# A change to a kernel

A Trainium2 kernel in raw Bass. Each change is traced through the code before it is run; then its result is given, and at the end why.

## The inputs

From the reference program:

~~~python
D_MODEL = 1024
BATCH = 1
SEQ = 1024
DEPTH = 1
HEAD_DIM = 64
A_GROUPS = ((128, 1), (512, 4), (2048, 16))
A_HEADS = 4
A_QKV_COLS = len(A_GROUPS) * 3 * A_HEADS * HEAD_DIM
A_OUT = A_HEADS * HEAD_DIM
B_Q_HEADS = 8
B_KV_HEADS = 2
B_GROUP = B_Q_HEADS // B_KV_HEADS
B_WINDOW = 128
B_Q_COLS = B_Q_HEADS * HEAD_DIM
B_KV_COLS = B_KV_HEADS * HEAD_DIM
M_HEADS = 4
M_HEAD_DIM = 128
M_Q_COLS = M_HEADS * M_HEAD_DIM
MEM_LEN = 256
IN_SPLITS = (A_QKV_COLS,
             A_QKV_COLS + B_Q_COLS,
             A_QKV_COLS + B_Q_COLS + B_KV_COLS,
             A_QKV_COLS + B_Q_COLS + 2 * B_KV_COLS)
IN_COLS = IN_SPLITS[-1] + M_Q_COLS
N_BRANCH = 3
D_FF = 2816
CONV_WIDTH = 3
ROPE_THETA = 500000.0
ROPE_DIM_FRAC = 4
BLOCK = 128
EPS = 1e-6
kernel_name = 'hybrid_dilated_swa_memory_convffn'
_drawn_inputs = setup_inputs
def setup_inputs(seed: int = 0) -> dict:
    key = jax.random.key(seed)
    ks = jax.random.split(key, 32)
    f32 = jnp.float32
    L = DEPTH
    def w(k, shape, fan_in):
        return jax.random.normal(k, shape, f32) * (fan_in ** -0.5)
    def gain(k, shape):
        return 1.0 + 0.02 * jax.random.normal(k, shape, f32)
    positions = (jax.random.randint(ks[2], (BATCH, 1), 0, 1024, dtype=jnp.int32)
                 + jnp.arange(SEQ, dtype=jnp.int32)[None, :])
    return {
        'x': jax.random.normal(ks[0], (BATCH, SEQ, D_MODEL), f32),
        'mem': jax.random.normal(ks[1], (BATCH, MEM_LEN, D_MODEL), f32),
        'positions': positions,
        'attn_norm': gain(ks[3], (L, D_MODEL)),
        'w_in': w(ks[4], (L, D_MODEL, IN_COLS), D_MODEL),
        'a_q_norm': gain(ks[5], (L, len(A_GROUPS), HEAD_DIM)),
        'a_k_norm': gain(ks[6], (L, len(A_GROUPS), HEAD_DIM)),
        'b_q_norm': gain(ks[7], (L, HEAD_DIM)),
        'b_k_norm': gain(ks[8], (L, HEAD_DIM)),
        'b_sinks': jax.random.normal(ks[9], (L, B_Q_HEADS), f32),
        'mem_norm': gain(ks[10], (L, D_MODEL)),
        'w_mem_kv': w(ks[11], (L, D_MODEL, 2 * M_Q_COLS), D_MODEL),
        'm_q_norm': gain(ks[12], (L, M_HEAD_DIM)),
        'm_k_norm': gain(ks[13], (L, M_HEAD_DIM)),
        'w_o_a': w(ks[14], (L, A_OUT, D_MODEL), A_OUT),
        'w_o_b': w(ks[15], (L, B_Q_COLS, D_MODEL), B_Q_COLS),
        'w_o_m': w(ks[16], (L, M_Q_COLS, D_MODEL), M_Q_COLS),
        'w_gate': w(ks[17], (L, D_MODEL, N_BRANCH * D_MODEL), D_MODEL),
        'b_gate': 0.01 * jax.random.normal(ks[18], (L, N_BRANCH * D_MODEL), f32),
        'w_out': w(ks[19], (L, D_MODEL, D_MODEL), D_MODEL),
        'ffn_norm': gain(ks[20], (L, D_MODEL)),
        'w_up': w(ks[21], (L, D_MODEL, 2 * D_FF), D_MODEL),
        'conv_w': w(ks[22], (L, CONV_WIDTH, 2 * D_FF), CONV_WIDTH),
        'conv_b': 0.01 * jax.random.normal(ks[23], (L, 2 * D_FF), f32),
        'w_down': w(ks[24], (L, D_FF, D_MODEL), D_FF),
    }
def setup_inputs(seed=0):
    import zlib
    import numpy as np
    out = dict(_drawn_inputs(seed))
    spreads = {}
    factors = {'attn_norm': 8.0,
     'a_q_norm': 8.0,
     'a_k_norm': 8.0,
     'b_q_norm': 8.0,
     'b_k_norm': 8.0,
     'b_sinks': 55.203,
     'mem_norm': 8.0,
     'm_q_norm': 8.0,
     'm_k_norm': 8.0,
     'b_gate': 33.767,
     'ffn_norm': 10.677,
     'conv_b': 20.917}
    for name, (base, spread) in spreads.items():
        noise = np.random.default_rng([zlib.crc32(name.encode()), seed]).standard_normal(out[name].shape)
        drawn = base * np.exp(spread * noise) if base else spread * noise
        out[name] = jnp.asarray(drawn.astype(out[name].dtype))
    for name, factor in factors.items():
        out[name] = (out[name] * factor).astype(out[name].dtype)
    return out
~~~

## The kernel

This version passes the check below. Parts that the changes do not touch are left out, as marked.

~~~python
import math
from collections import namedtuple
from contextlib import ExitStack
import concourse.bass as bass
import numpy as np
from concourse import mybir
F32 = mybir.dt.float32
F32R = mybir.dt.float32r
I32 = mybir.dt.int32
ALU = mybir.AluOpType
ACT = mybir.ActivationFunctionType
AX = mybir.AxisListType
P = 128
EPS = 1e-6
MASKED = 1e30
START_MIN = 3e38
ROPE_THETA = 500000.0
ROT = 16
HALF = ROT // 2
STAGES = [
# ... lines 21 to 29 left out
KIND = [STAGES[s][0] for s, _ in JOBS]
# ... lines 31 to 102 left out
for _j in range(NJ + LAG + 1):
    _pairs = [n for n, (j, _) in enumerate(PAIRS) if j == _j - LAG]
# ... lines 105 to 116 left out
def parts(j):
# ... lines 118 to 126 left out
    total = sum(cost[p] for p, _ in order)
    steps, run, k = [], 0, 0
    for part, slice_ in order:
        run += cost[part]
        ended = []
        while k < 8 and 8 * run >= (k + 1) * total:
            ended.append(k)
            k += 1
# ... lines 135 to 141 stand in the diff
    last = "b" if KIND[j] in B_BEHIND else "a"
    done = []
    for part, k, ended in parts(j):
        done += [8 * (JOBS[j][0] + 1) + k] if part == last else []
        if step in ended:
            return done
        if ended:
            done = []
# ... lines 150 to 153 left out
def layer(nc, x, mem, positions, attn_norm, w_in, a_q_norm, a_k_norm, b_q_norm, b_k_norm, b_sinks,
          mem_norm, w_mem_kv, m_q_norm, m_k_norm, w_o_a, w_o_b, w_o_m, w_gate, b_gate, w_out,
          ffn_norm, w_up, conv_w, conv_b, w_down, out):
    S, D = x.shape[1], x.shape[2]
# ... lines 158 to 164 left out
    with ExitStack() as whole:
        def sb(name, shape, dt=F32, ctx=whole):
            return ctx.enter_context(nc.sbuf_tensor(name, shape, dt))
        def sem(name):
            return whole.enter_context(nc.semaphore(name))
        ps = whole.enter_context(nc.psum_tensor("ps", [P, 8, 512], F32))
        act_hi = sb("act_hi", [P, NK, S], F32R)
        act_lo = sb("act_lo", [P, NK, S], F32R)
        ident = sb("ident", [P, P])
        ident_ready = sem("ident_ready")
# ... lines 175 to 191 left out
        input_projections(nc, x_t, mem_t, positions, attn_norm, w_in, a_q_norm, a_k_norm, b_q_norm,
                          b_k_norm, b_sinks, mem_norm, w_mem_kv, m_q_norm, m_k_norm, w_gate, w_raw, first_gate,
                          first_gate_in, stats_dram, factor_dram, ps, act_hi, act_lo, ident, ident_ready, half_power, attn_out,
                          mem_parts, gathered_odd)
        with ExitStack() as middle:
# ... lines 197 to 221 left out
            ffn = feed_forward(nc, sem, w_up, w_down, out_t, ps, act_hi, act_lo, attn_out, attn_lo, staging, taps, ffn_area,
                               late_slot, f_hi, f_lo, t_all, s1_odd, f_in, edge, blocks)
            gates_and_outputs(nc, x_t, w_gate, b_gate, w_o_a, w_o_b, w_o_m, w_out, ffn_norm, conv_w, conv_b, w_up, ps,
                              act_hi, act_lo, ident, half_power, attn_out, attn_hi, attn_lo, first_gate, first_gate_in,
# ... lines 226 to 238 left out
def input_projections(nc, x_t, mem_t, positions, attn_norm, w_in, a_q_norm, a_k_norm, b_q_norm, b_k_norm,
                      b_sinks, mem_norm, w_mem_kv, m_q_norm, m_k_norm, w_gate, w_raw, first_gate, first_gate_in, stats_dram, factor_dram, ps, act_hi, act_lo,
                      ident, ident_ready, half_power, attn_out, mem_parts, gathered_odd):
    NK, S = act_hi.shape[1], act_hi.shape[2]
    NX = 10
    inv_d = 1.0 / (NK * P)
    with ExitStack() as ctx:
        def sb(name, shape, dt=F32):
            return ctx.enter_context(nc.sbuf_tensor(name, shape, dt))
        def sem(name):
            return ctx.enter_context(nc.semaphore(name))
# ... lines 250 to 256 left out
        rope_cos = sb("rope_cos", [P, 3, 8, ROT])
        rope_sin = sb("rope_sin", [P, 3, 8, ROT])
# ... lines 259 to 270 left out
        prob = sb("prob", [P, 4, 2, 256])
        prob_t = sb("prob_t", [P, 2, 2, 2, P])
        square = sb("square", [P, 640])
        qk = sb("qk", [P, 2, 640])
        rope_a = sb("rope_a", [P, 10, ROT])
        rope_b = sb("rope_b", [P, 10, ROT])
        head_ss = sb("head_ss", [P, 2, 10])
        head_rstd = sb("head_rstd", [P, 2, 10])
        small = sb("small", [P, 2, 20])
        parity = sb("parity", [P, 2])
        pos_i = sb("pos_i", [P, 3, 8], I32)
# ... lines 282 to 287 stand in the diff
        x_in = [sem(f"x_in{n}") for n in range(6)]
        pos_in, const_in = sem("pos_in"), sem("const_in")
        masks_built = sem("masks_built")
# ... lines 291 to 297 stand in the diff
        proj_done, sq_done, ss_done, rstd_done, normed, roped = (
            sem(n) for n in ("proj_done", "sq_done", "ss_done", "rstd_done", "normed", "roped"))
        v_done, turned, q_done, k_done = (sem(n) for n in ("v_done", "turned", "q_done", "k_done"))
        scored, min_done, exp_done, prob_done, prob_turned, prob_copied, pv_done, o_done, sink_gap, sink_exp = (
            sem(n) for n in ("scored", "min_done", "exp_done", "prob_done", "prob_turned", "prob_copied",
                             "pv_done", "o_done", "sink_gap", "sink_exp"))
        stats_out, stats_in, shift_ready, shift_exp, factors_ready, factors_out, factor_used = (
            sem(n) for n in ("stats_out", "stats_in", "shift_ready", "shift_exp", "factors_ready",
# ... lines 306 to 310 left out
        PB, TQ, SC, PT, OB = 2, 3, 4, 6, 7
        def proj_a(j):
            return ps[:, j % 2, :]
        proj_b = ps[:, PB, 0:256]
        def x_half(n, h):
            return ps[:, (SC + h, PT + h)[n % 2] if n < 4 else TQ, :]
        scores = ps[:, SC:SC + 2, :].rearrange("p e (u n) -> p u e n", u=2)
        prob_turn = ps[:, PT, :].rearrange("p (e b n) -> p e b n", e=2, b=2)
# ... lines 319 to 335 left out
            return attn_out[:, (first - 4) // 2, 512 * (first % 2):512 * (first % 2 + pieces)]
        def x_parts(n):
            if n < 8:
                return act_hi[:, :, n * P:(n + 1) * P], act_lo[:, :, n * P:(n + 1) * P]
            return tuple(mem_parts[:, p + n - 8, :].rearrange("p (k n) -> p k n", n=P) for p in (2, 0))
        def x_split(eng, n):
            even = sum(x_low_on_pool(m) for m in range(n))
            if even:
# ... lines 344 to 350 stand in the diff
            eng.tensor_tensor(lo, x_slot[n].rearrange("p (k n) -> p k n", n=P), hi.bitcast(F32), ALU.subtract
                              ).then_inc(x_lo_pool if x_low_on_pool(n) else x_lo_dve, 1)
        def w_split(eng, n):
            on_pool, on_dve = low_count(n)
            eng.wait_ge(w_lo_pool, on_pool)
            if on_dve:
                eng.wait_ge(w_lo_dve, on_dve)
        def w_low(eng, n):
            na, nb = STAGES[n // 8][4:6]
            eng.wait_ge(w_hi_done, n + 1)
            eng.tensor_tensor(w_lo[:, n % 8, 0:na + nb], raw(n)[:, 0:na + nb],
                              w_hi[:, n % 8, 0:na + nb].bitcast(F32), ALU.subtract
                              ).then_inc(w_lo_pool if low_on_pool(n) else w_lo_dve, 1)
# ... lines 364 to 381 left out
        def count_b(n):
            return sum(KIND[j] == "B" for j, _ in PAIRS[:n])
        def count_bm(n):
            return sum(KIND[j] != "A" for j, _ in PAIRS[:n])
        def prob_of(n, u):
            return prob[:, 2 * (n % 2) + u, :, :]
# ... lines 388 to 396 left out
        def _(sp):
            def load_x(n):
                sp.dma_start(x_slot[n], x_t[n] if n < 8 else mem_t[n - 8]).then_inc(x_in[X_GROUP[n]], 16)
            def load_slice(n):
                kind, _, _, col, na, nb, _ = STAGES[n // 8]
                src = w_mem_kv if kind in ("memk", "memv") else w_in
                k = n % 8
                if raw_before(n) is not None:
# ... lines 405 to 418 stand in the diff
                                     (384, b_q_norm[0]), (448, b_k_norm[0]), (512, m_q_norm[0]), (640, m_k_norm[0])):
                        sp.dma_start(gains[:, off:off + src.shape[0]], src.partition_broadcast(P)).then_inc(const_in, 16)
                    sp.dma_start(neg_sink[:, :], b_sinks[0].partition_broadcast(P)).then_inc(const_in, 16)
# ... lines 422 to 434 stand in the diff
            load_constants()
            for n in range(4, 8):
                load_x(n)
            def reorder_stats():
                sp.wait_ge(exp_done, 2 * pairs_before(last_job_of[3] + 1))
                sp.dma_start(stats_dram[0].rearrange("(t p) c -> p t c", p=P), stats[:, 0]).then_inc(stats_out, 16)
                for b in range(2):
                    sp.dma_start(stats_dram[1].rearrange("(b i r) c -> b i r c", b=2, r=4)[b],
# ... lines 443 to 458 left out
            for n in range(8, 8 * len(STAGES)):
# ... lines 460 to 473 left out
                load_slice(n)
            for q in (4, 5):
                load_factors(q)
            w_split(sp, 8 * len(STAGES) - 1)
            sp.dma_start(first_gate, w_gate[0].rearrange("(k p) n -> p k n", p=P)[:, :, 0:P]).then_inc(first_gate_in, 16)
        @block.gpsimd
        def _(pool):
            chain = [0]
            def link(ins):
# ... lines 483 to 501 stand in the diff
                link(pool.tensor_scalar(row_rstd[:, n:n + 1], row_sums[:, n:n + 1], inv_d, EPS, ALU.mult, ALU.add))
                pool.tensor_tensor(row_rstd[:, n:n + 1], row_rstd[:, n:n + 1], half_power[:, 0:1],
                                   ALU.pow).then_inc(x_rstd, 1)
            def norm_and_rope(j):
                s, t = JOBS[j]
                kind, order, g = STAGES[s][:3]
                if kind not in QK_KINDS:
# ... lines 509 to 512 left out
                link(pool.tensor_scalar(head_rstd[:, i % 2, 0:nh], head_ss[:, i % 2, 0:nh], 1.0 / dh, EPS,
                                        ALU.mult, ALU.add))
# ... lines 515 to 522 left out
                for h0, h1, off in parts:
                    ins = pool.tensor_tensor(buf[:, h0:h1, :], buf[:, h0:h1, :],
                                             gains[:, off:off + dh].unsqueeze(1).to_broadcast([P, h1 - h0, dh]), ALU.mult)
# ... lines 526 to 530 left out
                if kind == "A" and g == 0 and t == 0:
                    pool.wait_ge(rope_ready, 1)
                cos = rope_cos[:, order, t, :].unsqueeze(1).to_broadcast([P, nh, ROT])
                sin = rope_sin[:, order, t, :].unsqueeze(1)
                link(pool.tensor_tensor(rope_a[:, 0:nh, :], buf[:, :, 0:ROT], cos, ALU.mult))
                link(pool.tensor_tensor(rope_b[:, 0:nh, 0:HALF], buf[:, :, HALF:ROT],
                                        sin[:, :, 0:HALF].to_broadcast([P, nh, HALF]), ALU.mult))
                link(pool.tensor_tensor(rope_b[:, 0:nh, HALF:ROT], buf[:, :, 0:HALF],
                                        sin[:, :, HALF:ROT].to_broadcast([P, nh, HALF]), ALU.mult))
                pool.tensor_tensor(buf[:, :, 0:ROT], rope_a[:, 0:nh, :], rope_b[:, 0:nh, :],
                                   ALU.add).then_inc(roped, 1)
            def gather_low(j):
                gather_from(pool, j)
# ... lines 544 to 552 stand in the diff
            for j in range(NJ + LAG + 1):
                if 0 <= j - 1 < NJ:
# ... lines 555 to 562 stand in the diff
                    gather_low(j + 1)
        @block.scalar
        def _(act):
            def x_high(n):
                act.wait_ge(x_gained, 2 * n + 2)
                if n == 8:
                    x_split(act, 4)
                act.activation(x_parts(n)[0], x_slot[n].rearrange("p (k n) -> p k n", n=P), ACT.Copy).then_inc(x_hi, 1)
            chain = [0]
            def link(ins):
                chain[0] += 1
                ins.then_inc(act_chain, 1)
                act.wait_ge(act_chain, chain[0])
            def x_square(n):
                act.wait_ge(x_in[X_GROUP[n]], 16 * X_GROUP.count(X_GROUP[n]))
# ... lines 578 to 586 stand in the diff
                if n >= 8:
                    act.wait_ge(w_used, n - 7)
                act.activation(w_hi[:, n % 8, 0:na + nb], raw(n)[:, 0:na + nb], ACT.Copy).then_inc(w_hi_done, 1)
            def squares(j):
                kind = KIND[j]
                act.wait_ge(proj_done, j + 1)
                if kind in QK_KINDS:
                    i = count(QK_KINDS, j)
# ... lines 595 to 614 left out
            def copy_q(j):
# ... lines 616 to 623 left out
                scale = -(1.0 / math.sqrt(128 if kind == "M" else 64))
                act.activation(q_ring[:, j % RQ, 0:nb, :], ps[:, TQ, :].rearrange("p (b n) -> p b n", n=P)[:, 0:nb, :],
                               ACT.Copy, scale=scale).then_inc(q_done, 1)
            def exps(n):
# ... lines 628 to 630 left out
                for u in range(2):
# ... lines 632 to 634 left out
                    for e in range(2):
                        low, total = unit_stats(n, u, e)
                        src = scores[:, u, e, :] if kind == "M" else prob_of(n, u)[:, e, c0:256]
                        ins = act.activation(prob_of(n, u)[:, e, c0:256], src, ACT.Exp, bias=low, scale=-1.0, accum_out=total)
                        if e == 0:
                            link(ins)
                    ins.then_inc(exp_done, 1)
                if kind == "B":
                    act.wait_ge(sink_gap, count_b(n) + 1)
                    act.activation(small[:, n % 2, 8:12], small[:, n % 2, 8:12], ACT.Exp).then_inc(sink_exp, 1)
            def copy_probs(n, u):
                c0 = 0 if has_prev(PAIRS[n][0]) else 1
                act.wait_ge(prob_turned, 2 * n + u + 1)
# ... lines 648 to 661 stand in the diff
            x_square(3)
            for j in range(NJ + LAG + 1):
                if 0 <= j - 1 < NJ:
                    squares(j - 1)
                for n in released(j - 1, 7):
                    cast_slice(n)
# ... lines 668 to 674 stand in the diff
                    if k in step_slices(j):
                        n = steps_before(j) + step_slices(j).index(k)
                        at(copy_probs, n - 1, 0)
                        at(exps, n)
                    if k in second_turns(j):
                        at(copy_probs, steps_before(j) + second_turns(j)[k] - 1, 1)
                    if j == 1 and k in (1, 5):
                        x_high(2 if k == 1 else 3)
# ... lines 683 to 692 left out
        def _(dve):
            chain = [0]
            def link(ins):
                chain[0] += 1
                ins.then_inc(dve_chain, 1)
                dve.wait_ge(dve_chain, chain[0])
            def x_scale(n):
                dve.wait_ge(x_rstd, n + 1)
                dve.tensor_scalar(x_slot[n], x_slot[n], row_rstd[:, n:n + 1], None, ALU.mult).then_inc(x_scaled, 1)
            def x_gain(n, h):
                dve.wait_ge(x_turned, 2 * n + h + 1)
                if n == 0:
                    dve.wait_ge(gain_ready, 1)
# ... lines 706 to 753 stand in the diff
                    return
                i = count(QK_KINDS, j)
                nh, dh = {"memk": (4, 128), "A": (8, 64), "B": (10, 64), "M": (4, 128)}[kind]
                dve.wait_ge(sq_done, i + 1)
                if i >= 2:
                    dve.wait_ge(rstd_done, i - 1)
                dve.tensor_reduce(head_ss[:, i % 2, 0:nh], square[:, 0:nh * dh].rearrange("p (h d) -> p h d", d=dh),
                                  AX.X, ALU.add).then_inc(ss_done, 1)
            def normalise(j):
# ... lines 763 to 774 left out
                if kind == "B":
                    dve.wait_ge(v_done, count(V_KINDS, j + 1))
                    link(dve.tensor_tensor(buf[:, 0:ha, :].rearrange("p (u e) d -> p e u d", e=2),
                                           proj_a(j).rearrange("p (e u d) -> p e u d", e=2, d=dh),
                                           head_rstd[:, i % 2, 0:ha].rearrange("p (e u) -> p e u", e=2).unsqueeze(3)
                                           .to_broadcast([P, 2, 4, dh]), ALU.mult))
                else:
                    ins = dve.tensor_tensor(buf[:, 0:ha, :], proj_a(j).rearrange("p (h d) -> p h d", d=dh), rstd[:, 0:ha, :], ALU.mult)
                if kind == "B":
                    ins = dve.tensor_tensor(buf[:, ha:nh, :], proj_b[:, 0:P].rearrange("p (h d) -> p h d", d=dh),
                                            rstd[:, ha:nh, :], ALU.mult)
# ... lines 786 to 788 left out
            def copy_k(j):
# ... lines 790 to 795 left out
                bank = ps[:, TQ, :].rearrange("p (b n) -> p b n", n=P)
# ... lines 797 to 805 left out
            def minima(n):
# ... lines 807 to 812 left out
                if kind == "M":
                    dve.tensor_reduce(small[:, n % 2, 0:4].rearrange("p (u e) -> p u e", u=2), scores, AX.X, ALU.min
# ... lines 815 to 819 left out
                for u in range(2):
                    for e in range(2):
                        low, _ = unit_stats(n, u, e)
# ... lines 823 to 836 left out
            def divide(n):
# ... lines 838 to 847 left out
                for u in range(2):
                    for e in range(2):
                        i = 16 + 2 * u + e
                        ins = dve.tensor_scalar(prob_of(n, u)[:, e, c0:256], prob_of(n, u)[:, e, c0:256],
                                                small[:, n % 2, i:i + 1], None, ALU.mult)
# ... lines 853 to 855 left out
            def copy_out(n):
# ... lines 857 to 860 left out
                dve.tensor_copy(attn_out[:, rows[0]:rows[1], t * P:(t + 1) * P],
                                ps[:, OB, 0:P * (rows[1] - rows[0])].rearrange("p (u n) -> p u n", n=P)).then_inc(o_done, 1)
            def merge_factors():
# ... lines 864 to 879 left out
                for g in range(3):
                    link(dve.tensor_tensor(f[:, g], e[:, g], sums[g], ALU.mult))
# ... lines 882 to 884 left out
                for g in range(3):
                    ins = dve.tensor_tensor(f[:, g], e[:, g], total, ALU.mult)
# ... lines 887 to 889 left out
            def merge_use(m):
# ... lines 891 to 894 left out
                if g == 0:
                    dve.tensor_tensor(dst, rows, dst, ALU.mult).then_inc(factor_used, 1)
                    dve.wait_ge(factor_used, m + 1)
                    return
                src = attn_out[:, 2 * g + pair, :]
                if g == 1:
                    src = src.rearrange("p (r b i) -> p b i r", r=4, b=2)[:, half]
                    rows, dst = (a.rearrange("p (i r) -> p i r", r=4) for a in (rows, dst))
                else:
                    src = src.rearrange("p (t i) -> p i t", t=8)[:, half * 64:(half + 1) * 64]
                    rows, dst = (a.rearrange("p (i t) -> p i t", t=8) for a in (rows, dst))
                dve.tensor_tensor(src, rows, src, ALU.mult).then_inc(factor_used, 1)
# ... lines 907 to 937 stand in the diff
                    x_gain(j + 2, 0)
                if 0 <= j - 1 < NJ and 0 not in step_slices(j):
                    normalise(j - 1)
                for k in range(8):
                    if k in step_slices(j):
                        n = steps_before(j) + step_slices(j).index(k)
                        at(minima, n)
                        at(copy_out, n - 2)
# ... lines 946 to 948 left out
                        kind = KIND[j - LAG] if j - LAG < NJ else None
                        if kind in ("B", "M") and k == step + DIVIDE_BEHIND[kind]:
                            at(divide, steps_before(j) + step_slices(j).index(step))
                    if k == 0 and 0 in step_slices(j) and 0 <= j - 1 < NJ:
                        normalise(j - 1)
                    if k == 3 and j == 1:
                        for h in range(2):
# ... lines 956 to 963 stand in the diff
                        x_scale(j + 3)
                    if 0 <= j - 1 < NJ and k == turn_at(j - 1)[KIND[j - 1] == "B"]:
                        copy_k(j - 1)
                    for n in released(j, k) if k < 7 else []:
                        w_low(dve, n)
                if j == merge_from:
                    merge_factors()
# ... lines 971 to 976 stand in the diff
                pe.wait_ge(x_scaled, n + 1)
                if n == 1:
                    pe.wait_ge(gain_ready, 1)
                elif n in (2, 3):
                    pe.wait_ge(x_gained, 2 * n - 4 + h + 1)
                elif n >= 4 and h == 0:
                    bank_free(n - 3, 0)
                elif n >= 4:
                    pe.wait_ge(x_gained, 2 * n + 1)
                for k in range(4):
                    ins = pe.transpose(x_half(n, h)[:, k * P:(k + 1) * P], x_slot[n][:, (4 * h + k) * P:(4 * h + k + 1) * P],
                                       ident[:])
# ... lines 989 to 994 stand in the diff
                n = 8 * s + k
                if part == "a" and k == 0:
                    if kind in ("memk", "memv"):
                        x_split(pe, NX - 1 + t)
                    elif s == 0:
                        x_split(pe, t + 1)
                    if strided(j):
# ... lines 1002 to 1033 left out
            def turn(j, batch):
# ... lines 1035 to 1042 left out
                bank = ps[:, TQ, :].rearrange("p (b n) -> p b n", n=P)
                buf = qk[:, i % 2, :]
                if kind == "B" and batch == 1:
                    ins = pe.transpose(bank[:, 0, :], buf[:, 512:640], ident[:])
                else:
                    for b in range(4):
                        ins = pe.transpose(bank[:, b, :], buf[:, b * P:(b + 1) * P], ident[:])
# ... lines 1050 to 1078 left out
            def turn_probs(n, u):
# ... lines 1080 to 1086 left out
                for e in range(2):
                    for b in range(0 if has_prev(j) else 1, 2):
                        ins = pe.transpose(prob_turn[:, e, b, :], prob_of(n, u)[:, e, b * P:(b + 1) * P], ident[:])
                ins.then_inc(prob_turned, 1)
            def weigh_values(n):
# ... lines 1092 to 1099 left out
                for u in range(2):
                    for e in range(2):
                        for b in range(first, 2):
                            if kind == "M":
                                h = 2 * u + e
                                value = v_mem[:, b, h * P:(h + 1) * P]
                                dst = ps[:, OB, h * P:(h + 1) * P]
                            else:
                                c = 64 * (2 * u + e if kind == "A" else e)
                                value = v_ring[:, (j - 1 + b) % RK, c:c + 64]
                                dst = ps[64 * e:64 * e + 64, OB, u * P:(u + 1) * P]
# ... lines 1111 to 1180 left out
def gates_and_outputs(nc, x_t, w_gate, b_gate, w_o_a, w_o_b, w_o_m, w_out, ffn_norm, conv_w, conv_b, w_up, ps,
                      act_hi, act_lo, ident, half_power, attn_out, attn_hi, attn_lo, first_gate, first_gate_in,
# ... lines 1183 to 1189 left out
    HALF = [slice(0, 512), slice(512, 1024)]
    with ExitStack() as ctx:
        def sem(name):
            return ctx.enter_context(nc.semaphore(name))
# ... lines 1194 to 1210 left out
        def turned(t):
            return ps[:, 4 + 2 * (t % 2):6 + 2 * (t % 2), :].rearrange("p b n -> p (b n)")
# ... lines 1213 to 1242 left out
        def gate_bank(p, i):
            return ps[:, gate_product(p, i) % 8, :]
# ... lines 1245 to 1260 left out
        def _(sp):
# ... lines 1262 to 1299 left out
            with nc.allow_non_contiguous_dma(reason="one bias or gain per partition"):
# ... lines 1301 to 1361 left out
        def _(act):
# ... lines 1363 to 1500 left out
            act.activation(taps[:].rearrange("p j n -> p (j n)"), ps[:, 0, 0:4 * TAPS], ACT.Copy).then_inc(edge.taps_ready, 1)
            ffn.scalar(act)
        @block.gpsimd
        def _(pool):
# ... lines 1505 to 1559 left out
            for t in range(NT):
# ... lines 1561 to 1565 left out
                pool.tensor_scalar(rstd[:, t:t + 1], sums[:, t:t + 1], 1.0 / D, EPS, ALU.mult, ALU.add).then_inc(x1_rs, 1)
# ... lines 1567 to 1576 left out
        def _(dve):
# ... lines 1578 to 1689 left out
            def weigh(f, b, half):
# ... lines 1691 to 1697 left out
                dve.tensor_tensor(dst, ps[:, 4 + at % 4, :], gate[:, GATE_AT[b], HALF[half]], ALU.mult).then_inc(weighed, 1)
# ... lines 1699 to 1711 left out
            def gained(t):
# ... lines 1713 to 1715 left out
                dve.tensor_tensor(ffn.transposed(t), turned(t).rearrange("p (k n) -> p k n", n=P),
                                  gain.unsqueeze(2).to_broadcast([P, NK, P]), ALU.mult).then_inc(x1_gained, 1)
# ... lines 1718 to 1720 left out
            for n, (t, half) in enumerate(SUMS):
# ... lines 1722 to 1725 left out
                dve.tensor_tensor(dst, ps[:, n % 4, :], dst, ALU.add).then_inc(x1_done, 1)
# ... lines 1727 to 1733 left out
                dve.tensor_scalar(staged[:, t % 2, :], x1[:, t, :], rstd[:, t:t + 1], None, ALU.mult).then_inc(x1_scaled, 1)
# ... lines 1735 to 1737 left out
        def _(pe):
# ... lines 1739 to 1787 left out
            for f in range(NK):
                for b in range(BR):
# ... lines 1790 to 1794 left out
                    for half in range(2):
# ... lines 1796 to 1800 left out
                        for i in range(tiles):
                            for m, (w, a) in enumerate(((o_hi, attn_hi), (o_hi, attn_lo), (o_lo, attn_hi))):
                                ins = pe.matmul(ps[:, 4 + at % 4, :], w[:, i0 + i, :], a[:, t0 + i, HALF[half]],
                                                start=(i == 0 and m == 0), stop=(i == tiles - 1 and m == 2))
                        ins.then_inc(out_summed, 1)
            def turn(t):
# ... lines 1807 to 1809 left out
                for k in range(NK):
                    ins = pe.transpose(turned(t)[:, k * P:(k + 1) * P], staged[:, t % 2, k * P:(k + 1) * P], ident[:])
                ins.then_inc(x1_turned, 1)
            def share(n, k):
                t, half = SUMS[n]
                slot = WO_SLOT[half * NK + k]
                for i, (a, w) in enumerate(((act_hi, 0), (act_hi, 1), (act_lo, 0))):
                    ins = pe.matmul(ps[:, n % 4, :], a[:, k, t * P:(t + 1) * P], wo[:, slot, w, :],
# ... lines 1818 to 1838 left out
            for j in range(4):
                ins = pe.transpose(ps[:, 0, j * TAPS:(j + 1) * TAPS], taps_raw[:, j, :], ident[0:TAPS, 0:TAPS])
# ... lines 1841 to 1847 left out
def feed_forward(nc, sem, w_up, w_down, out_t, ps, act_hi, act_lo, attn_out, attn_lo, staging, taps, ffn_area, late_slot,
                 f_hi, f_lo, t_all, s1_odd, f_in, edge, blocks):
    NK, S, NT = act_hi.shape[1], act_hi.shape[2], 8
    FT = w_down.shape[1] // P
    H = S // 2
    HALF = [slice(0, H), slice(H, S)]
# ... lines 1854 to 1900 left out
    def bank(p, i):
        return ps[:, bank_of(p, i), :]
# ... lines 1903 to 1912 left out
        if part in PARTS:
# ... lines 1914 to 2060 left out
    def t_sums(dve, t):
        x2, x1 = transposed(t), transposed(t - 4)
        own = attn_out[:, t, :].rearrange("p (k n) -> p k n", n=P)
# ... lines 2064 to 2067 left out
        dve.tensor_tensor(own[:, 4:NK], x2[:, 4:NK], x2[:, 0:4], ALU.subtract).then_inc(edge.t_made, 1)
        dve.tensor_tensor(own[:, 0:4], x2[:, 0:4], x1[:, 0:4], ALU.subtract).then_inc(edge.t_made, 1)
        dve.wait_ge(edge.t_made, at + 2)
        dve.tensor_tensor(x1[:, 0:4], own[:, 4:NK], x1[:, 0:4], ALU.add).then_inc(edge.t_made, 1)
# ... lines 2072 to 2078 left out
    def scalar(act):
# ... lines 2080 to 2103 left out
        def own_tap(p, e):
# ... lines 2105 to 2118 left out
            act.activation(conv[:, e, :], u(p)[:, e, :], ACT.Identity, scale=taps[:, 2, feature:feature + 1],
# ... lines 2120 to 2219 left out
    def vector(dve):
        def other_taps(p, e):
# ... lines 2222 to 2224 left out
            dve.scalar_tensor_tensor(out=dst[:, 1:S], in0=src[:, 0:S - 1], scalar=taps[:, 1, feature:feature + 1],
                                     in1=dst[:, 1:S], op0=ALU.mult, op1=ALU.add).then_inc(tapped, 1)
            dve.wait_ge(tapped, at + 1)
            dve.scalar_tensor_tensor(out=dst[:, 2:S], in0=src[:, 0:S - 2], scalar=taps[:, 0, feature:feature + 1],
                                     in1=dst[:, 2:S], op0=ALU.mult, op1=ALU.add).then_inc(tapped, 1)
        def product(p):
            dve.wait_ge(silu_done, p + 1)
            dve.wait_ge(tapped, 4 * p + 2)
            dve.tensor_tensor(conv[:, 0, :], conv[:, 0, :], conv[:, 1, :], ALU.mult).then_inc(z_done, 1)
# ... lines 2234 to 2266 left out
        def add(h, i):
# ... lines 2268 to 2272 left out
            dve.tensor_tensor(dst, ps[:, BANK[i], :], dst, ALU.add).then_inc(y_added, 1)
# ... lines 2274 to 2342 left out
    def tensor(pe):
# ... lines 2344 to 2371 left out
        def share(h, k, i):
# ... lines 2373 to 2376 left out
            for n, (a, b) in enumerate(((0, 0), (0, 1), (1, 0))):
                ins = pe.matmul(ps[:, BANK[i], :], z[a], w[b][:, HALF[half]],
# ... lines 2379 to 2403 left out
_INS = ['x', 'mem', 'positions', 'attn_norm', 'w_in', 'a_q_norm', 'a_k_norm', 'b_q_norm', 'b_k_norm', 'b_sinks',
# ... lines 2405 to 2424 left out
~~~

## The check

Each version is built for the chip and then run in the instruction-level simulator with its race detector on. The run must end, and the outputs must be finite and agree with the reference within bounds. A version can fail by a data race, a semaphore race, a deadlock, NaN or inf, wrong values, a read of memory that it has not written, or a refusal by the build. The simulator fills memory that was never written with NaN and refuses most reads of bytes that still belong to an earlier tile. The race detector takes semaphore waits and drains, with what follows from them, as order. Queue order serves between TensorE's matmuls and transposes, except in the row-tile case below; on another engine it does not order a compute instruction's write after an earlier compute instruction's read, whatever the distance. It also counts as data races, when nothing orders them, two engines on one PSUM bank and 32-partition quadrant, reads included; two matmuls from different row tiles of one tiling mode into one bank and quadrant; and two Pool instructions in which different Q7 cores both read or both write the same 16 partitions, the cores being counted from each operand's start partition. A wait on an engine's compute instruction covers its earlier compute instructions. Most reads of SBUF or PSUM bytes last written under another tensor's name are refused, padding included.

## Change 1, to the kernel above

~~~diff
--- before.py
+++ after.py
@@ -135,7 +135,7 @@
         steps.append((part, slice_, ended))
     return steps
 def low_on_pool(n):
-    return n in (0, 2, 4, 6, 7)
+    return n in (0, 2, 4, 6)
 def released(j, step):
     if not 0 <= j < NJ or not is_last(j) or j == NJ - 1:
         return []
@@ -282,6 +282,8 @@
         pos_f = sb("pos_f", [P, 3, 8])
         freq = sb("freq", [P, HALF])
         angle = prob[:, 1, :, :].rearrange("p a b -> p (a b)")[:, 0:384].rearrange("p (s n) -> p s n", s=2)
+        pos_rows, row_pos = prob[0:8, 3, 0, 0:P].bitcast(I32), prob[0:8, 3, 1, 0:P]
+        own_signs = prob[:, 2, 1, 0:64]
         turns = prob_t[:, 0, :, :, :].rearrange("p e b n -> p (e b n)")[:, 0:384].rearrange("p (s n) -> p s n", s=2)
         merge = {n: sb(f"merge_{n}", [P, w]) for n, w in
                  (("max", 32), ("e", 96), ("total", 32), ("f", 96))}
@@ -291,7 +293,7 @@
         gain_in, gain_turned, gain_ready = sem("gain_in"), sem("gain_turned"), sem("gain_ready")
         x_sq, x_rstd, x_scaled, x_turned, x_gained, x_hi, x_lo_pool, x_lo_dve = (
             sem(n) for n in ("x_sq", "x_rstd", "x_scaled", "x_turned", "x_gained", "x_hi", "x_lo_pool", "x_lo_dve"))
-        angles_ready, sines_ready, rope_ready = sem("angles_ready"), sem("sines_ready"), sem("rope_ready")
+        pos_cast, pos_turned, angles_ready, rope_ready = sem("pos_cast"), sem("pos_turned"), sem("angles_ready"), sem("rope_ready")
         sink_ready = sem("sink_ready")
         raw_in = [sem(f"raw_in{n}") for n in range(10)]
         w_hi_done, w_lo_pool, w_lo_dve, w_used = (sem(n) for n in ("w_hi_done", "w_lo_pool", "w_lo_dve", "w_used"))
@@ -344,7 +346,7 @@
                 eng.wait_ge(x_lo_pool, even)
             eng.wait_ge(x_lo_dve, n - even)
         def x_low_on_pool(n):
-            return n % 2 == 0 and n > 0
+            return n % 2 == 0 and n > 2
         def x_low(eng, n):
             eng.wait_ge(x_hi, n + 1)
             hi, lo = x_parts(n)
@@ -405,14 +407,6 @@
                     w_split(sp, raw_before(n))
                 sp.dma_start(raw(n)[:, 0:na + nb],
                              src[0, k * P:(k + 1) * P, col:col + na + nb]).then_inc(raw_in[raw_group(n)], 16)
-            def load_positions():
-                with nc.allow_non_contiguous_dma(reason="positions, once"):
-                    p0 = positions[0]
-                    sp.dma_start(pos_i[:, 0, :], p0.rearrange("(t p) -> p t", p=P)).then_inc(pos_in, 16)
-                    for b in range(2):
-                        sp.dma_start(pos_i[:, 1, :].rearrange("p (r b) -> p b r", b=2)[:, b],
-                                      p0.rearrange("(b i r) -> b i r", b=2, r=4)[b]).then_inc(pos_in, 16)
-                    sp.dma_start(pos_i[:, 2, :], p0.rearrange("(i t) -> i t", t=8)).then_inc(pos_in, 16)
             def load_constants():
                 with nc.allow_non_contiguous_dma(reason="gains, once"):
                     for off, src in ((0, a_q_norm[0].rearrange("g d -> (g d)")), (192, a_k_norm[0].rearrange("g d -> (g d)")),
@@ -422,13 +416,10 @@
             load_x(0)
             sp.dma_start(gain_rows[0:NK, :], attn_norm[0].rearrange("(k p) -> k p", p=P)).then_inc(gain_in, 16)
             sp.dma_start(gain_rows[NK:2 * NK, :], mem_norm[0].rearrange("(k p) -> k p", p=P)).then_inc(gain_in, 16)
-            for n in range(4):
+            for n in range(2):
                 load_slice(n)
             load_x(1)
-            for n in range(4, 6):
-                load_slice(n)
-            load_positions()
-            for n in range(6, 8):
+            for n in range(2, 8):
                 load_slice(n)
             for n in (2, 3):
                 load_x(n)
@@ -483,19 +474,19 @@
                 chain[0] += 1
                 ins.then_inc(pool_chain, 1)
                 pool.wait_ge(pool_chain, chain[0])
-            link(pool.memset(ident[:], 0.0))
-            pool.affine_select(out=ident[:], in_=ident[:], compare_op=ALU.not_equal, fill=1.0, base=0,
-                               pattern=[[-1, P]], channel_multiplier=1).then_inc(ident_ready, 1)
             link(pool.memset(half_power[:], -0.5))
             freqs = np.exp(np.arange(HALF, dtype=np.float32) * np.float32(-2.0 * math.log(ROPE_THETA) / ROT))
             for f in range(HALF):
                 link(pool.memset(freq[:, f:f + 1], float(freqs[f])))
+            link(pool.memset(ident[:], 0.0))
+            pool.affine_select(out=ident[:], in_=ident[:], compare_op=ALU.not_equal, fill=1.0, base=0,
+                               pattern=[[-1, P]], channel_multiplier=1).then_inc(ident_ready, 1)
             link(pool.memset(masks[:], 0.0))
             for m, sign, base in ((0, 1, -1), (1, 1, 0), (2, -1, 0), (3, -1, 0)):
                 link(pool.affine_select(out=masks[:, m, :], in_=masks[:, m, :], compare_op=ALU.is_ge, fill=MASKED,
                                         base=base, pattern=[[sign, P]], channel_multiplier=-sign))
-            link(pool.memset(prob[:, 1, 1, 0:64], 0.0))
-            pool.affine_select(out=prob[:, 1, 1, 0:64], in_=prob[:, 1, 1, 0:64], compare_op=ALU.not_equal, fill=MASKED,
+            link(pool.memset(own_signs, 0.0))
+            pool.affine_select(out=own_signs, in_=own_signs, compare_op=ALU.not_equal, fill=MASKED,
                                base=0, pattern=[[-2, 64]], channel_multiplier=1).then_inc(masks_built, 1)
             def x_rms(n):
                 pool.wait_ge(x_sq, n + 1)
@@ -544,9 +535,8 @@
                 pool.tensor_copy(gathered(j)[:, 1], columns(act_lo, j)).then_inc(lo_gathered, 1)
             x_rms(0)
             w_low(pool, 0)
-            w_low(pool, 2)
             x_rms(1)
-            for k in (4, 6, 7):
+            for k in (2, 4, 6):
                 w_low(pool, k)
             x_rms(2)
             x_rms(3)
@@ -555,8 +545,6 @@
                     norm_and_rope(j - 1)
                 if 4 <= j + 3 < NX:
                     x_rms(j + 3)
-                if j == 1:
-                    x_low(pool, 2)
                 if 4 <= j + 2 < NX and j % 2 == 0:
                     x_low(pool, j + 2)
                 if strided(j + 1):
@@ -578,9 +566,16 @@
                 if n >= 1:
                     act.wait_ge(x_sq, n)
                 act.activation(squares_junk[:], x_slot[n], ACT.Square, accum_out=row_sums[:, n:n + 1]).then_inc(x_sq, 1)
-            def sines():
+            def rope_tables():
                 act.wait_ge(angles_ready, 1)
-                act.activation(turns[:, :, :], angle[:, :, :], ACT.Sin).then_inc(sines_ready, 1)
+                cos_v = angle[:, 0, :].rearrange("p (o f) -> p o f", f=HALF)
+                sin_v = angle[:, 1, :].rearrange("p (o f) -> p o f", f=HALF)
+                rc = rope_cos[:].rearrange("p o t f -> p (o t) f")
+                rs = rope_sin[:].rearrange("p o t f -> p (o t) f")
+                act.activation(rc[:, :, 0:HALF], cos_v, ACT.Sin)
+                act.activation(rc[:, :, HALF:ROT], cos_v, ACT.Sin)
+                act.activation(rs[:, :, 0:HALF], sin_v, ACT.Sin, scale=-1.0)
+                act.activation(rs[:, :, HALF:ROT], sin_v, ACT.Sin).then_inc(rope_ready, 1)
             def cast_slice(n):
                 _, _, _, col, na, nb, _ = STAGES[n // 8]
                 act.wait_ge(raw_in[raw_group(n)], 16 * raw_uses(n))
@@ -648,14 +643,22 @@
                 if n >= 1:
                     act.wait_ge(pv_done, n)
                 act.activation(prob_t[:, u, :, c0:2, :], prob_turn[:, :, c0:2, :], ACT.Copy).then_inc(prob_copied, 1)
+            def load_positions():
+                with nc.allow_non_contiguous_dma(reason="positions, once"):
+                    p0 = positions[0]
+                    act.dma_start(pos_rows, p0.rearrange("(t p) -> t p", p=P)).then_inc(pos_in, 16)
+                    act.dma_start(pos_i[:, 1, :].rearrange("p (b r) -> p b r", b=2),
+                                  p0.rearrange("(b i r) -> i b r", b=2, r=4)).then_inc(pos_in, 16)
+                    act.dma_start(pos_i[:, 2, :], p0.rearrange("(i t) -> i t", t=8)).then_inc(pos_in, 16)
+            load_positions()
             act.wait_ge(gain_turned, 1)
             act.activation(norm_gain[:].rearrange("p a k -> p (a k)"), ps[:, OB, 0:2 * NK], ACT.Copy).then_inc(gain_ready, 1)
             x_square(0)
-            for k in range(4):
+            for k in range(2):
                 cast_slice(k)
+            x_square(1)
             x_high(0)
-            x_square(1)
-            for k in range(4, 8):
+            for k in range(2, 8):
                 cast_slice(k)
             x_high(1)
             x_square(2)
@@ -668,7 +671,7 @@
                 if 4 <= j + 3 < NX:
                     x_square(j + 3)
                 if j == 1:
-                    sines()
+                    rope_tables()
                 if strided(j + 1):
                     gather_high(j + 1)
                 for k in range(8):
@@ -706,48 +709,42 @@
                 g = norm_gain[:, n // 8, 4 * h:4 * h + 4].unsqueeze(2).to_broadcast([P, 4, P])
                 dve.tensor_tensor(x_slot[n][:, 512 * h:512 * h + 512].rearrange("p (k n) -> p k n", n=P),
                                   x_half(n, h).rearrange("p (k n) -> p k n", n=P), g, ALU.mult).then_inc(x_gained, 1)
-            def angles():
-                dve.wait_ge(pos_in, 16 * 4)
+            def own_masks():
                 dve.wait_ge(masks_built, 1)
-                link(dve.tensor_reduce(parity[:, 1:2], prob[:, 1, 1, 0:64], AX.X, ALU.add))
+                link(dve.tensor_reduce(parity[:, 1:2], own_signs, AX.X, ALU.add))
                 link(dve.tensor_scalar(parity[:, 0:1], parity[:, 1:2], -1.0, MASKED, ALU.mult, ALU.add))
                 own = masks[:, 3, :].rearrange("p (i h) -> p h i", h=2)
                 for h in range(2):
-                    ins = dve.tensor_scalar(own[:, h, :], own[:, h, :], parity[:, h:h + 1], None, ALU.max)
-                    if h == 0:
-                        link(ins)
-                link(ins)
-                link(dve.tensor_copy(pos_f[:], pos_i[:]))
+                    link(dve.tensor_scalar(own[:, h, :], own[:, h, :], parity[:, h:h + 1], None, ALU.max))
+            def cast_positions():
+                dve.wait_ge(pos_in, 16 * 3)
+                dve.tensor_copy(row_pos, pos_rows).then_inc(pos_cast, 1)
+                link(dve.tensor_copy(pos_f[:, 1, :].rearrange("p (r b) -> p b r", b=2), pos_i[:, 1, :].rearrange("p (b r) -> p b r", b=2)))
+                link(dve.tensor_copy(pos_f[:, 2, :], pos_i[:, 2, :]))
+                dve.wait_ge(pos_turned, 1)
+                link(dve.tensor_copy(pos_f[:, 0, :], ps[:, PB, 0:8]))
+            def angles():
+                dve.wait_ge(ident_ready, 1)
                 for part in range(2):
                     link(dve.tensor_tensor(angle[:, part, :].rearrange("p (o f) -> p o f", f=HALF),
                                            pos_f[:].rearrange("p o t -> p (o t)").unsqueeze(2).to_broadcast([P, 24, HALF]),
                                            freq[:].unsqueeze(1).to_broadcast([P, 24, HALF]), ALU.mult))
-            def reduce_angles():
-                magic = 1.5 * 2.0 ** 23
-                two_pi = 2.0 * math.pi
-                part1 = 6.28125
-                part2 = 507.0 / 262144.0
-                part3 = two_pi - part1 - part2
+            magic = 1.5 * 2.0 ** 23
+            two_pi = 2.0 * math.pi
+            part1 = 6.28125
+            part2 = 507.0 / 262144.0
+            part3 = two_pi - part1 - part2
+            def whole_turns():
                 link(dve.tensor_scalar(turns[:, 0, :], angle[:, 0, :], 1.0 / two_pi, 0.25, ALU.mult, ALU.add))
                 link(dve.tensor_scalar(turns[:, 0, :], turns[:, 0, :], magic, None, ALU.add))
                 link(dve.tensor_scalar(turns[:, 1, :], angle[:, 1, :], 1.0 / two_pi, magic, ALU.mult, ALU.add))
                 link(dve.tensor_scalar(turns[:, :, :], turns[:, :, :], -magic, None, ALU.add))
-                for part in (part1, part2, part3):
-                    link(dve.scalar_tensor_tensor(out=angle[:, :, :], in0=turns[:, :, :], scalar=-part, in1=angle[:, :, :],
-                                                  op0=ALU.mult, op1=ALU.add))
+            def less_turns(part):
+                link(dve.scalar_tensor_tensor(out=angle[:, :, :], in0=turns[:, :, :], scalar=-part, in1=angle[:, :, :],
+                                              op0=ALU.mult, op1=ALU.add))
+            def bounded_angles():
                 link(dve.tensor_scalar(angle[:, 0, :], angle[:, 0, :], math.pi / 2, None, ALU.add))
                 dve.tensor_scalar(angle[:, :, :], angle[:, :, :], 3.1415925, -3.1415925, ALU.min, ALU.max).then_inc(angles_ready, 1)
-            def rope_tables():
-                dve.wait_ge(sines_ready, 1)
-                cos_v = turns[:, 0, :].rearrange("p (o f) -> p o f", f=HALF)
-                sin_v = turns[:, 1, :].rearrange("p (o f) -> p o f", f=HALF)
-                rc = rope_cos[:].rearrange("p o t f -> p (o t) f")
-                rs = rope_sin[:].rearrange("p o t f -> p (o t) f")
-                link(dve.tensor_copy(rc[:, :, 0:HALF], cos_v))
-                link(dve.tensor_copy(rc[:, :, HALF:ROT], cos_v))
-                link(dve.tensor_scalar(rs[:, :, 0:HALF], sin_v, -1.0, None, ALU.mult))
-                dve.tensor_copy(rs[:, :, HALF:ROT], sin_v).then_inc(rope_ready, 1)
-                dve.wait_ge(rope_ready, 1)
             def sum_squares(j):
                 kind = KIND[j]
                 if kind not in QK_KINDS:
@@ -907,31 +904,38 @@
                 dve.wait_ge(factor_used, m + 1)
                 dve.tensor_tensor(dst, dst, src, ALU.add).then_inc(group_added, 1)
                 dve.wait_ge(group_added, 4 * pair + 2 * (g - 1) + half + 1)
+            cast_positions()
+            angles()
+            whole_turns()
+            less_turns(part1)
+            less_turns(part2)
             x_scale(0)
-            w_low(dve, 1)
             for h in range(2):
                 x_gain(0, h)
+            w_low(dve, 1)
             x_low(dve, 0)
+            x_scale(1)
             w_low(dve, 3)
-            x_scale(1)
+            less_turns(part3)
+            bounded_angles()
             w_low(dve, 5)
             for h in range(2):
                 x_gain(1, h)
+            w_low(dve, 7)
             x_low(dve, 1)
             x_scale(2)
-            angles()
-            reduce_angles()
+            x_scale(3)
             for j in range(NJ + LAG + 1):
                 if 0 <= j - 1 < NJ:
                     sum_squares(j - 1)
                 for n in released(j - 1, 7):
                     w_low(dve, n)
                 if j == 1:
-                    x_scale(3)
                     for h in range(2):
                         x_gain(2, h)
-                    rope_tables()
+                    own_masks()
                 if j == 2:
+                    dve.wait_ge(rope_ready, 1)
                     dve.wait_ge(const_in, 16 * 7)
                     link(dve.tensor_scalar(neg_sink[:, :], neg_sink[:, :], -1.0, None, ALU.mult))
                 if 4 <= j + 2 < NX:
@@ -956,8 +960,8 @@
                             x_gain(3, h)
                     if k == 3 and 4 <= j + 2 < NX:
                         x_gain(j + 2, 1)
-                    if k == 5 and j == 1:
-                        x_low(dve, 3)
+                    if k in (2, 5) and j == 1:
+                        x_low(dve, 2 if k == 2 else 3)
                     if k == 5 and 4 <= j + 2 < NX and j % 2 == 1:
                         x_low(dve, j + 2)
                     if k == 6 and 4 <= j + 3 < NX:
@@ -971,6 +975,8 @@
         @block.tensor
         def _(pe):
             pe.wait_ge(ident_ready, 1)
+            pe.wait_ge(pos_cast, 1)
+            pe.transpose(ps[:, PB, 0:8], row_pos, ident[0:8, 0:8]).then_inc(pos_turned, 1)
             pe.wait_ge(gain_in, 32)
             pe.transpose(ps[:, OB, 0:2 * NK], gain_rows, ident[0:2 * NK, 0:2 * NK]).then_inc(gain_turned, 1)
             def turn_x(n, h):
@@ -989,6 +995,8 @@
                 ins.then_inc(x_turned, 1)
             for h in range(2):
                 turn_x(0, h)
+            for _ in range(14):
+                pe.transpose(ps[:, TQ, 0:P], ident[:], ident[:])
             def project(j, part, k):
                 s, t = JOBS[j]
                 kind, order, _, _, na, nb, tiles = STAGES[s]
~~~

### Trace

1. Hunks in order.
   - `low_on_pool` loses 7.
   - New views sit in `prob`: `pos_rows` (slot 3, row 0, I32), `row_pos` (slot 3, row 1) and `own_signs` (slot 2).
   - Semaphores `pos_cast` and `pos_turned` arrive; `sines_ready` goes.
   - `x_low_on_pool` needs n > 2.
   - SP drops the position loads and moves `load_x(1)` ahead of slices 2..7.
   - Pool puts `freq` before `ident`, builds `own_signs` in slot 2, does `w_low` 0, 2, 4, 6 and no `x_low(2)`.
   - ACT loads the positions, reorders its prologue, and writes `rope_cos`/`rope_sin` directly.
   - DVE splits the angle work, moves it first, adds `own_masks` and takes over `w_low` 7 and `x_low` 2.
   - PE adds one transpose into bank 2 and 14 into bank 3.

2. Split counts for w. DVE now does 1, 3, 5, 7 and Pool does 0, 2, 4, 6, each `w_low` incrementing the semaphore that `low_on_pool` picks. `released` gives n >= 8, where `low_on_pool` is false, and DVE does those. `low_count` is left out; whether it derives from `low_on_pool` is not visible.

3. Split counts for x. Pool does 4, 6, 8 (j = 2, 4, 6). DVE does 0, 1 in the prologue, 2 and 3 at j = 1 (k = 2, 5), then 5, 7, 9. `x_split(3)` gives even = 0 and waits x_lo_dve >= 3, met by 0, 1, 2. `x_split(5)` waits pool 1 and dve 4. `x_split(10)` waits 3 and 7. Both orders ascend, so the counts name the right tiles.

4. Position layout. `pos_rows` is [8, 128], row t holding p0[128t + p]; its transpose is [128, 8], column t, the old order 0. For order 1 the DMA puts p0[512b + 4i + r] at column 4b + r, and the cast moves it to 2r + b through `"p (r b) -> p b r"`. That equals the old layout. Order 2 is unchanged. Three DMAs give 48, and DVE waits `16 * 3`, the full total. The values are below 2048, exact in fp32.

5. Are the new operands legal? The DMAs are issued from ACT (HWDGE) with no cast, I32 to a bitcast I32 view. The transpose takes fp32 [8, 128] with `ident[0:8, 0:8]` and writes fp32 PSUM. DVE reads PSUM and writes SBUF with a single input. Every partition start is 0. Nothing here is refused by a rule of the Trainium skill.

6. Start-up cycle? ACT issues its DMAs with no wait before them. DVE casts and increments `pos_cast`. PE waits `ident_ready` (Pool, which waits on nobody), then `pos_cast`, transposes, and increments `pos_turned`. DVE copies. PE then turns the gains, ACT makes `gain_ready`, squares x 0, Pool makes x_rstd 1, and `x_scale(0)` goes. The chain runs forward.

7. Does DVE read `freq` before it exists? `angles` waits `ident_ready`. The `freq` memsets are linked and precede the ident select, so that wait covers them.

8. Bank 2 is read by DVE for `pos_f[:, 0, :]` and later written by PE as `proj_b`. That copy is linked before `x_scale(0)`, and `turn_x(0, 0)` waits `x_scaled` 1, so every projection follows the read. The 14 warm-up transposes go to bank 3. At that time DVE reads banks 4 and 5 (`x_half` for n = 0). Bank 3 has no reader until PE refills it through `turn_x(4)` or `turn`; those are in PE queue order with full row use. No conflict of engines on a bank and quadrant.

9. Prologue by hand. ACT: square 0, cast 0, 1, square 1, high 0, cast 2..7, high 1, square 2, 3. DVE: scale 0, gain 0, w_low 1 (w_hi 2), x_low 0 (x_hi 1), scale 1 (x_rstd 2), w_low 3 (w_hi 4), part3 and bounds, w_low 5, gain 1, w_low 7, x_low 1, scale 2, scale 3. Pool: rms 0, w_low 0, rms 1 (x_sq 2), w_low 2, 4, 6, rms 2, rms 3. ACT's `x_high(1)` needs x_gained 4, which DVE gives before it needs squares 2 and 3. So `x_scale(3)` before the loop is met.

10. Can `w_low(dve, 7)` behind `x_gain(1, h)` close a cycle? It would if PE turned x 1 only after slice 7 of job 0. PE's loop is left out, so the place of `turn_x(1, h)` is not visible. `x_low(1)` also sits behind that gain and job 1 needs it, so the turn belongs inside job 0; a place before slice 7 leaves no cycle. This stays a residual risk.

11. Iteration j = 1. DVE does `x_gain(2)`, then `x_low(2)` at k = 2, which needs x_hi 3. ACT does `x_high(2)` at k = 1, needing x_gained 6, already given. `x_gain(3)` at k = 3 comes before `x_high(3)` and `x_low(3)` at k = 5. Pool waits `rope_ready` in `norm_and_rope(0)`; ACT runs `rope_tables` after `squares(0)`, and nothing printed before it there waits on roped.

12. Rope tables. Four Sin activations read `angle`, whose last write increments `angles_ready`; earlier ones are linked. The third uses scale -1, and sin(-a) = -sin(a) matches the old negation, the argument staying within 3.1415925. The increment on the last one covers the earlier three. The (o t) and f order agrees with `pos_f`.

13. Is `angle` (slot 1) overwritten while ACT reads it? DVE waits `rope_ready` at j = 2, and any score passes through `roped`, which follows that semaphore on Pool. ACT's own exp into slot 1 waits on later work of those chains, so its earlier read is ordered too. `turns` in `prob_t` is read by DVE only, and `copy_probs` follows `angles_ready`.

14. Slots 2 and 3. `own_signs` is written by Pool and read by DVE after `masks_built`, each step linked; it no longer lies inside `angle`. `row_pos` is read by PE before `pos_turned`, which DVE awaits long before `minima`. The homes of `gain_rows`, `squares_junk` and `x_slot` are left out. Squares run on to tile 9, when `prob` is busy with pairs, so the junk buffer is unlikely to lie there.

15. Removed waits. `sines_ready` had its only printed uses in the removed code. `own_masks` runs on DVE before the masking in `minima`, and its last link has completed.

16. Weighing. No printed line gives a fault. The riskiest new access is the DVE read of bank 2 beside the later `proj_b` writes, closed by `link(dve.tensor_copy(pos_f[:, 0, :], ps[:, PB, 0:8]))` ahead of `x_scale(0)` and by `pe.wait_ge(x_scaled, n + 1)`. What remains is the hidden place of `turn_x(1)`, `low_count` and hidden aliases of `prob`. The forecast is a pass.

Verdict before the run: it passes the check (chance of passing: 79 in 100).

### Result

The version passed the check. It also gave the right result on a Trainium2 chip.

## Why change 1 passed

A near version failed with a data race:

~~~text
RaceCondition: Single-core race (core 0)
WRITE(act_lo) without proper synchronization with prior op WRITE(act_lo) which is DVE instruction #38, but this WRITE is only synchronized with DVE instructions through #37.
Prior Instruction I-2354 : DVE TensorTensor wait:S[x_hi]>=3 out=[dt.float32r@act_lo_set+256:[[8192, 128], [1024, 8], [1, 128]]] in=[dt.float32@attn_out_set+4096:[[10240, 128], [1, 1024]], dt.float32@act_hi_set+256:[[8192, 128], [1024, 8], [1, 128]]] op=AluOpType.subtract  update:S[x_lo_pool]++1
[cut]
~~~

From that version to this one:

~~~diff
--- before.py
+++ after.py
@@ -347,5 +347,5 @@
             eng.wait_ge(x_lo_dve, n - even)
         def x_low_on_pool(n):
-            return n % 2 == 0 and n > 0
+            return n % 2 == 0 and n > 2
         def x_low(eng, n):
             eng.wait_ge(x_hi, n + 1)
@@ -546,6 +546,4 @@
                 if 4 <= j + 3 < NX:
                     x_rms(j + 3)
-                if j == 1:
-                    x_low(pool, 2)
                 if 4 <= j + 2 < NX and j % 2 == 0:
                     x_low(pool, j + 2)
~~~

The easiest place to break was the low part of x tile 2, which this change moves from Pool to DVE.

Three places must agree. `if k in (2, 5) and j == 1:` makes DVE write it, the `x_low(pool, 2)` call must go, and `return n % 2 == 0 and n > 2` must route its increment to `x_lo_dve`.

The near version had the DVE call but kept `if j == 1: x_low(pool, 2)` and `n > 0`. Its message names a DVE TensorTensor that waits `x_hi>=3`, writes `act_lo` from element 256 (tile 2) and updates `x_lo_pool`. That is `x_low(dve, 2)` under the old predicate. The second write is not named in full; it is likely Pool's `x_low(2)`. Both calls wait only for `x_hi` 3, so neither orders the other. They would also raise `x_lo_pool` five times for four Pool tiles, so `x_split(3)`'s wait for 1 could be met by either.

Here tile 2 has one writer, and `x_split(3)` waits for `x_lo_dve` 3, made by tiles 0, 1, 2 in DVE order.

The deciding rule, that two engines' writes to the same bytes need a wait between them, comes from the message and from the skill's overview page, which calls unsynced concurrent access a real hazard. The version passed in the simulator and, separately, on the chip.

The trace in hindsight. Step 3 decided it: it listed who makes each low part, gave tile 2 to DVE alone, and its counts of 0 and 3, 1 and 4, 3 and 7 recount correctly. Steps 2 and 10 rested on left-out lines (`low_count`, the place of `turn_x(1, h)`), and step 14 guessed that the squares' junk buffer does not alias `prob`; step 15 relied on masking inside the left-out part of `minima`. The pass settles these doubts for this version. Step 16 named the bank 2 read as the riskiest access, whereas the near version broke at tile 2, which step 3 had already closed.

To carry over. When a change moves one tile's work to another engine, check that the old call is gone, that exactly one engine writes the tile, and that the predicate choosing the semaphore and the wait counts names the new engine.
